# A change to a kernel

A Trainium2 kernel in Tile. Each change is traced through the code before it is run; then its result is given, and at the end why.

## The inputs

From the reference program:

~~~python
D_MODEL = 1024
BATCH = 1
SEQ = 2048
DEPTH = 1
N_META = 16
GRID_W = 64
N_HEADS = 8
N_KV_HEADS = 2
HEAD_DIM = 64
Q_BLOCK = 128
ROPE_THETA = 10000.0
ATTN_WIDTH = N_HEADS * HEAD_DIM
KV_WIDTH = N_KV_HEADS * HEAD_DIM
SSM_WIDTH = D_MODEL // 2
SSM_GROUP = 16
SSM_GROUPS = SSM_WIDTH // SSM_GROUP
SSM_STATE = 64
DT_MIN = 1e-3
DT_MAX = 1e-1
N_EXPERTS = 16
EXPERT_FF = D_MODEL
CAPACITY_FACTOR = 2
IN_WIDTH = ATTN_WIDTH + 2 * KV_WIDTH + SSM_WIDTH + 2 * D_MODEL
SPLITS = (ATTN_WIDTH,
          ATTN_WIDTH + KV_WIDTH,
          ATTN_WIDTH + 2 * KV_WIDTH,
          ATTN_WIDTH + 2 * KV_WIDTH + SSM_WIDTH,
          ATTN_WIDTH + 2 * KV_WIDTH + SSM_WIDTH + D_MODEL)
DEEPNORM_ALPHA = (2.0 * DEPTH) ** 0.25
DEEPNORM_BETA = (8.0 * DEPTH) ** -0.25
LN_EPS = 1e-5
QK_EPS = 1e-6
kernel_name = "hybrid_gqa_s5_ecmoe_encoder"
~~~

The reference program's inputs, by name, type and shape:

~~~text
x: float32 [1, 2048, 1024]
meta_tokens: float32 [16, 1024]
ln_in_g: float32 [1024]
ln_in_b: float32 [1024]
w_in: float32 [1, 1024, 3328]
q_norm_g: float32 [1, 64]
k_norm_g: float32 [1, 64]
ssm_a_re: float32 [1, 2, 32, 64]
ssm_a_im: float32 [1, 2, 32, 64]
ssm_log_dt: float32 [1, 2, 32]
ssm_b_re: float32 [1, 2, 32, 64, 16]
ssm_b_im: float32 [1, 2, 32, 64, 16]
ssm_c_re: float32 [1, 2, 32, 16, 64]
ssm_c_im: float32 [1, 2, 32, 16, 64]
ssm_d: float32 [1, 32, 16]
w_glu: float32 [1, 512, 512]
b_glu: float32 [1, 512]
w_attn_br: float32 [1, 512, 1024]
w_ssm_br: float32 [1, 512, 1024]
w_o: float32 [1, 1024, 1024]
ln1_g: float32 [1, 1024]
ln1_b: float32 [1, 1024]
w_router: float32 [1, 1024, 16]
w_gate_e: float32 [1, 16, 1024, 1024]
w_up_e: float32 [1, 16, 1024, 1024]
w_down_e: float32 [1, 16, 1024, 1024]
ln2_g: float32 [1, 1024]
ln2_b: float32 [1, 1024]
~~~

## The kernel

This version passes the check below. Parts that the changes do not touch are left out, as marked.

~~~python
import math
from contextlib import ExitStack
import numpy as np
import concourse.bass as bass
import concourse.tile as tile
from concourse import mybir
from concourse._compat import with_exitstack
F32 = mybir.dt.float32
F32R = mybir.dt.float32r
F16 = mybir.dt.float16
BF16 = mybir.dt.bfloat16
I32 = mybir.dt.int32
# ... lines 13 to 16 left out
PSUM = bass.MemoryType.PSUM
D = 1024
S = 2048
NM = 16
L = S + NM
H = 8
G = 2
HD = 64
NT = S // 128
# ... lines 26 to 30 left out
NL = 2 * T - 1
# ... lines 32 to 36 left out
def f(t):
    return t.bitcast(F32)
@with_exitstack
def kernel_body(ctx, tc, x, meta, ln_in_g, ln_in_b, w_in, q_norm_g, k_norm_g,
# ... lines 41 to 45 left out
    V, A, PE, PL, SP = nc.vector, nc.scalar, nc.tensor, nc.gpsimd, nc.sync
    ctx.enter_context(tc.manual_schedule())
    def pool(reuse_waits="tile", **kw):
        return tc.tile_pool(reuse_waits=reuse_waits, **kw)
    def dram(name, shape, dt):
        if dbg and name in dbg:
            return dbg[name]
        return nc.dram_tensor(name, shape, dt).ap()
    h_d = dram("h_d", (S, D), F32)
    ht_d = dram("ht_d", (2, 8, 128, S), F32)
    q_d = dram("q_d", (2, 4, 128, S), F32)
# ... lines 57 to 97 left out
    def phase_a(cg, start_gates):
        cr = ExitStack()
        xp = cg.enter_context(pool(name="a_x", bufs=4, side="right"))
        with ExitStack() as c:
            wq = cr.enter_context(pool(name="a_q", bufs=1, side="right"))
            xg = cr.enter_context(pool(name="a_g", bufs=2, side="right"))
            px = cr.enter_context(pool(name="a_px", bufs=1, space=PSUM, side="right"))
# ... lines 105 to 107 left out
            pt = c.enter_context(pool(name="a_pt", bufs=1, space=PSUM))
            pq = c.enter_context(pool(name="a_pq", bufs=2, space=PSUM))
# ... lines 110 to 120 left out
            WH, WL, WR = [], [], []
            for p, (c0, c1) in zip((wq, wp), cols):
                WH.append(p.tile([128, 8, c1 - c0], F32R, name="wh"))
                WL.append(p.tile([128, 8, c1 - c0], F32R, name="wl"))
            g10 = wp.tile([128, 10, 64], F32, name="g10")
            s10 = wp.tile([128, 10, 64], F32, name="s10")
            def load_w(p, m, k):
                c0, c1 = cols[m]
                WR.append(p.tile([128, c1 - c0], F32, name="wr"))
                SP.dma_start(WR[-1], w_in[0, 128 * k:128 * k + 128, c0:c1])
            def split_w(m, k, eng):
                wr = WR.pop(0)
# ... lines 133 to 137 left out
            def rope_prep(t):
                cs, sn = RC[t]
                gc, gs = (xg.tile([128, 10, 64], F32, name="gc"), xg.tile([128, 10, 64], F32, name="gs"))
                PL.tensor_tensor(gc, g10, cs[:, None, :].to_broadcast([128, 10, 64]), op=OP.mult)
                PL.tensor_tensor(gs, s10, sn[:, None, :].to_broadcast([128, 10, 64]), op=OP.mult)
# ... lines 143 to 161 left out
            def store_ht(pr):
                for i, s in enumerate(HT[pr]):
                    SP.dma_start(ht_d[i, :, :, 256 * pr:256 * pr + 256].rearrange("k p t -> p k t"), f(s))
            def qkv(t, k0, k1):
# ... lines 166 to 171 left out
                for k in range(k0, k1):
                    for c0, c1 in ((0, 512), (512, 768))[t == NT:]:
                        for i, (a, w) in enumerate(((hi, WH[0]), (lo, WH[0]), (hi, WL[0]))):
                            PE.matmul(p[:n, c0:c1], a[:, k, o:o + n], w[:, k, c0:c1],
                                      start=(k == 0 and i == 0), stop=(k == 7 and i == 2))
            def rope(t):
# ... lines 178 to 183 left out
                (SP if t < NT else PL).dma_start(v_d[r0:r0 + n], vt[:n])
# ... lines 185 to 208 left out
            def qk_trans(t, j):
                n = 128 if t < NT else NM
                t0 = 128 * t if t < NT else S
# ... lines 212 to 222 left out
                dma = SP if t < NT - 2 else PL
                for i, sb in enumerate((hi, lo)):
                    if j == 0:
                        dma.dma_start(q_d[i, :, :, t0:t0 + n].rearrange("j p t -> p j t"), f(sb))
                    else:
                        dma.dma_start(k_d[i, :, t0:t0 + n], f(sb[:, 0, :n]))
            def u_mm(pr, j):
                hi, lo = HT[pr]
                pu = pt.tile([128, 2, 256], F32, name="pu")
                for m in (2 * j, 2 * j + 1):
                    c0 = 128 * m
                    for k in range(8):
                        for i, (a, w) in enumerate(((hi, WH[1]), (lo, WH[1]), (hi, WL[1]))):
# ... lines 236 to 244 left out
            def u_meta():
                hi, lo = HT[NT // 2]
                pu = pt.tile([128, 512], F32, name="pu")
                for k in range(8):
                    for i, (a, w) in enumerate(((hi, WH[1]), (lo, WH[1]), (hi, WL[1]))):
# ... lines 250 to 253 left out
                PL.dma_start(um_d, um[:NM])
# ... lines 255 to 271 left out
                for k in range(2, 8):
                    if k > 2:
                        split_w(0, k, V)
                    qkv(0, k, k + 1)
                    qkv(1, k, k + 1)
            rp = c.enter_context(pool(name="a_r", bufs=2))
            wr = cr.enter_context(pool(name="a_wr", bufs=3, side="right"))
            for g_ap, h0, n in ((q_norm_g, 0, 8), (k_norm_g, 8, 2)):
                src = bass.AP(tensor=g_ap.tensor, offset=g_ap.offset, ap=[[0, 128], [0, n], [1, 64]])
                SP.dma_start(g10[:, h0:h0 + n, :], src)
            gv = g10.rearrange("p h (i two) -> p h i two", two=2)
            sv = s10.rearrange("p h (i two) -> p h i two", two=2)
            for two in range(2):
                PL.tensor_copy(sv[:, :, :, two], gv[:, :, :, 1 - two])
            for t in range(2):
                load_rope(t)
            for k in range(3):
                load_w(wr, 1, k)
            load(3)
            norm(2)
            ln3 = ln_ops(sm, X[3], 128, gb, bb, "a")
            for k in range(8):
                split_w(1, k, (V, PL)[k % 2])
                if k > 1:
                    next(ln3, None)
                    next(ln3, None)
                if k + 3 < 8:
                    load_w(wr, 1, k + 3)
                if k == 4:
                    load_rope(2)
                    load_rope(3)
            for t in range(2):
                SP.dma_start(h_d[128 * t:128 * t + 128], X[t])
            store_ht(0)
            gg = iter(())
            for s in range(NT + 4):
                if s + 4 <= NT:
                    load(s + 4)
                    if s + 4 < NT:
                        load_rope(s + 4)
                if s < NT:
                    rope_prep(s)
                if 1 <= s < NT:
                    trans(s + 1)
                if s == NT:
                    gg = start_gates(xp)
                    next(gg)
                if 0 <= s - 3 < NT:
                    qk_trans(s - 3, 0)
                if s > NT:
                    next(gg, None)
                if 1 < s <= NT:
                    qkv(s, 0, 3)
                if s > NT:
                    next(gg, None)
                if 0 <= s - 3 <= NT:
                    qk_trans(s - 3, 1)
                if s > NT:
                    next(gg, None)
                if 3 < s + 2 <= NT:
                    norm(s + 2)
                if 0 <= s - 1 <= NT:
                    rope(s - 1)
                if 1 < s <= NT:
                    qkv(s, 3, 8)
                if 1 <= s <= NT:
                    u_mm((s - 1) // 2, (s - 1) % 2)
                if s == NT:
                    cr.close()
                    next(gg)
                    u_meta()
        return gg
    y_d = dram("y_d", (S, 512), F32)
    NP = (NT + 2) // 2
    MC = [(0, 414), (414, 414), (828, 412), (1240, 412), (1652, 412)]
    def phase_b(c):
        kp = c.enter_context(pool(name="b_k", bufs=1))
        idr = kp.tile([128, 128], F32R, name="idr")
        V.tensor_copy(idr, idf)
        ebias = kp.tile([128, 1], F32, name="ebias")
# ... lines 352 to 357 stand in the diff
                SP.dma_start(f(K1[g][r:r + 64]), k_d[0, 64 * g:64 * g + 64])
# ... lines 359 to 376 stand in the diff
            SP.dma_start(vf[:, :NT], v_d[:S].rearrange("(t p) d -> p t d", p=128))
        def prep_v():
            V.tensor_reduce(mx, vf, axis=AX.XY, op=OP.max, apply_absolute_value=True)
            yield
            p = po.tile([128, 512], F32, name="pm", bufs=2)
            PE.transpose(p[:1, :128], mx, idf)
            m1 = kp.tile([1, 2], F32, name="vm1")
            V.tensor_reduce(m1[:, 0:1], p[:1, :128], axis=AX.X, op=OP.max)
            V.tensor_scalar(m1[:, 0:1], m1[:, 0:1], 2.0 ** -10, 1e-30, op0=OP.mult, op1=OP.max)
            V.tensor_copy(m1[:, 1:2], m1[:, 0:1])
            on = kp.tile([1, 128], F32, name="on")
            V.memset(on, 1.0)
            yield
            p2 = po.tile([128, 512], F32, name="pm", bufs=2)
            PE.matmul(p2[:, 0:2], on, m1, start=True, stop=True)
            V.tensor_copy(vinv, p2[:, 0:1])
            vs = kp.tile([128, 1], F32, name="vs")
            V.reciprocal(vs, vinv)
            vv = vf.rearrange("p t (g d) -> p t g d", g=G)
            PL.memset(v16[:, :, :, 64:65], 1.0)
            yield
            for g in range(G):
                PL.tensor_scalar(v16[:, :, g, 0:64], vv[:, :, g], vs, None, op0=OP.mult)
                V.scalar_tensor_tensor(v16[:, :, g, 65:129], vv[:, :, g], vs, v16[:, :, g, 0:64],
                                       op0=OP.mult, op1=OP.subtract)
        units = [(qb, h) for qb in range(4) for h in range(H)][:dbg.get('units', 99) if dbg else 99]
        Q, MX, P, O, Y, PS = {}, {}, {}, {}, {}, {}
# ... lines 404 to 416 stand in the diff
            p = po.tile([128, 512], F32, name="pm", bufs=2)
            PE.matmul(p[:, :w], Q[n][0][:, 128 * j:128 * j + 128], K1[units[n][1] // 4][:, k0:k0 + w],
                      start=True, stop=True)
            pend.append((n, j, c, p, w))
        def max_red():
            n, j, c, p, w = pend.pop(0)
            V.tensor_reduce(MX[n][:, j, c:c + 1], p[:, :w], axis=AX.X, op=OP.max)
        def max_fin(n):
            nm = NMT[n % 2]
            m = qp.tile([128, 4, 2], F32, name="m4")
            V.tensor_reduce(m[:, :, 0], MX[n], axis=AX.X, op=OP.max, negate=True)
            V.tensor_reduce(m[:, :, 1].bitcast(F32R), MX[n], axis=AX.X, op=OP.max)
            V.tensor_reduce(nm[:, :, 64], MX[n], axis=AX.X, op=OP.max, negate=True)
            with nc.allow_low_precision(reason="the rest of the maximum is split off in the same format"):
                V.tensor_reduce(nm[:, :, 65], m, axis=AX.X, op=OP.add)
        def max_put(n):
            nm = NMT[n % 2]
            p = po.tile([128, 4, 128], F32, name="pm", bufs=2)
            for j in range(4):
                PE.matmul(p[:, j], nm[:, j], idr, start=True, stop=True)
            A.copy(Q[n][1][64:], p[64:].rearrange("p j q -> p (j q)"))
        def scores(n, i, a):
            g = units[n][1] // 4
            w = 2 if i < NT // 2 else 1
            m = 128 if i < NT // 2 else NM
            if a >= w:
                return
            if a == 0:
                PS[n, i] = ps.tile([128, 2, 512], F32, name="pS")
            p = PS[n, i]
            k0 = 128 * (2 * i + a)
            PE.matmul(p[:m, a], K2[g][:, k0:k0 + m], Q[n][1], start=True, stop=False)
            PE.matmul(p[:m, a], K1[g][:, k0:k0 + m], Q[n][0], start=False, stop=True)
            if a < w - 1:
                return
            e = pp.tile([128, 2, 512], F32, name="pe", bufs=PR["PE"]) if w == 2 else p[:, 1:]
            hi = pp.tile([128, 2, 512], F16, name="ph", bufs=PR["PH"])
            lo = pp.tile([128, 2, 512], F16, name="pl", bufs=PR["PH"])
            A.activation(e[:m, :w], p[:m, :w], AF.Exp, bias=ebias[:m], scale=HD ** -0.5)
            P[n, i] = e, hi, lo, m, w
        PR = dict(HI=(3,),  LAG=4, LEAD=3.75, PE=7, PH=5, LOS=2,
                  PROG=("SMTM/PPP/P/M/", "SMTMPP/PP/MM/M", "SMTM//PPPP/M/M"))
        PR.update((dbg or {}).get("PR", {}))
        def split_hi(n, i, on_v):
            e, hi, lo, m, w = P[n, i]
            if on_v and i in PR["HI"]:
                V.tensor_reduce(hi[:m, :w], e[:m, :w, :, None], axis=AX.X, op=OP.max)
            if not on_v and i not in PR["HI"]:
                A.copy(hi[:m, :w], e[:m, :w])
        def split_lo(n, i):
            e, hi, lo, m, w = P[n, i]
            (PL if w == 2 else V).tensor_tensor(lo[:m, :w], e[:m, :w], hi[:m, :w], op=OP.subtract)
        def pv(n, i, part):
            g = units[n][1] // 4
            e, hi, lo, m, w = P[n, i]
            if i == 0 and part == 0:
                O[n] = [po.tile([128, 2, 130], F32, name=f"po{b}") for b in range(2)]
            for a in range(w):
                kt = 2 * i + a
                for j in range(4):
                    if (4 * a + j) * 4 // (4 * w) != part:
                        continue
                    o = O[n][j // 2][:, j % 2]
                    last = kt == NT
                    PE.matmul(o[:, 0:129], hi[:m, a, 128 * j:128 * j + 128], v16[:m, kt, g, 0:129],
                              start=(kt == 0 and j % 2 == 0), stop=False, skip_group_check=True)
                    PE.matmul(o[:, 0:65], lo[:m, a, 128 * j:128 * j + 128], v16[:m, kt, g, 0:65],
                              start=False, stop=last, skip_group_check=True)
        def pv_out(n):
            t = sm.tile([128, 2, 2, 130], F32, name="t")
            for b in range(2):
                A.copy(t[:, b, :, :129], O[n][b][:, :, :129])
            O[n] = t
        def pv_fin(n):
            qb, h = units[n]
            if h == 0:
                Y[qb] = sm.tile([128, 4, 512], F32, name="y")
            y = Y[qb]
            t = O.pop(n).rearrange("p a b d -> p (a b) d")
            r = sm.tile([128, 4], F32, name="r")
            V.reciprocal(r, t[:, :, 64])
            PL.tensor_tensor(t[:, :, 0:64], t[:, :, 0:64], t[:, :, 65:129], op=OP.add)
            PL.tensor_tensor(y[:, :, 64 * h:64 * h + 64], t[:, :, 0:64],
# ... lines 500 to 508 stand in the diff
                n, j, c = pend[0][:3]
                max_red()
# ... lines 511 to 530 stand in the diff
        A.activation(dum, ebias, AF.Exp)
        pp = c.enter_context(pool(name="b_p", bufs=3))
        sm = c.enter_context(pool(name="b_sm", bufs=2))
        c2 = ExitStack()
        ps = c2.enter_context(pool(name="b_ps", bufs=2, space=PSUM, side="right"))
        LAG, LEAD = PR["LAG"], PR["LEAD"]
        NU = len(units)
        steps = [(n, i) for n in range(NU) for i in range(NP)]
        chunks = [(n, i) for n in range(1, NU) for i in range(20)]
        NC = len(chunks)
        done = 0
        vq, pvq = [], []
        for s in range(len(steps) + LAG):
            want = min(NC, int((s + LEAD) * 20 // NP))
# ... lines 545 to 550 stand in the diff
                split_lo(*steps[s - PR["LOS"]])
            if 0 < s <= len(steps) and steps[s - 1][1] in PR["HI"]:
                vq.insert(0, lambda st=steps[s - 1]: split_hi(*st, True))
            if fin and fin[0][0] == s:
                vq.append(lambda x=fin.pop()[1]: pv_fin(x))
            if s >= LAG:
                pvq += [(*steps[s - LAG], k) for k in range(4)]
            prog = PR["PROG"][s % len(PR["PROG"])]
            if s == len(steps) + LAG - 1:
                prog = prog.replace("P", "") + "P/" * len(pvq)
            for tok in prog:
                if tok == "M" and done < want:
                    if len(pend) == 2:
                        red_all()
                    max_mm(*chunks[done])
                    done += 1
                elif tok == "S" and live:
                    scores(n, i, 0)
                elif tok == "T":
                    if live:
                        scores(n, i, 1)
                    while put:
                        max_put(put.pop())
                elif tok == "P" and pvq:
                    u, k, part = pvq.pop(0)
                    pv(u, k, part)
                    if (k, part) == (NP - 1, 3):
                        pv_out(u)
                        fin.append((s + 2, u))
                elif tok == "/":
                    red_all()
                    if vq:
                        vq.pop(0)()
            if live:
                split_hi(n, i, False)
                if i == NP - 1:
                    vq.insert(0, lambda st=steps[s]: split_lo(*st))
            if s == len(steps) - 1:
                c2.close()
            if s == len(steps) + LAG - 1:
                while vq:
                    vq.pop(0)()
            yield "tail" if s >= len(steps) else "pre" if s == len(steps) - 40 else ""
        pv_fin(fin.pop()[1])
    kf_d = dram("kf_d", (32, 16, NL * 16), F32)
    yg_d = dram("yg_d", (32, 16, T, CX), F32)
    ys_d = dram("ys_d", (2, 4, 128, S), F32)
    gt_d = dram("gt_d", (16, 128, S), F32)
    def pipe(items, every=1):
        act, items, n = [], iter(items), 0
        while True:
            if n % every == 0:
                new = next(items, None)
                if new is not None:
                    act.append(new)
                elif not act:
                    return
            n += 1
            fill = 1
            for a in list(act):
                r = next(a, act)
                if r is act:
                    act.remove(a)
                elif r is not None:
                    fill += r - 1
            yield fill
    def ssm(c):
        tb = c.enter_context(pool(name="s_t", bufs=1))
        pp = c.enter_context(pool(name="s_p", bufs=2, space=PSUM))
        DG = 64
        def tt(o, a, b, op):
            V.tensor_tensor(o, a, b, op=op)
        VA = tb.tile([128, CB + 1, 2, 32], F32, name="VA")
        PL.memset(VA[:, 0], 0.0)
        SL = 8
        NS = CX // SL
        bbar = tb.tile([128, 2, 32, 16], F32, name="bbar")
        lo_t = tb.tile([128, 2, 2, 32, T + 1], F32, name="lo_t")
        cst = tb.tile([128, 2, DG, 16], F32, name="cst")
        lt = tb.tile([128, 2, 2, 32], F32, name="lt")
# ... lines 631 to 637 left out
        def do(fn, *a, **kw):
            q.append(lambda: fn(*a, **kw))
        def flush(n):
            while q:
                for _ in range(min(n, len(q))):
                    q.pop(0)()
                yield
        with pool(name="s_i", bufs=1) as ti:
# ... lines 646 to 651 left out
            for i, src in enumerate((ssm_a_re, ssm_a_im)):
# ... lines 653 to 663 left out
            for ri, (x0, x1) in enumerate(((ssm_b_re, ssm_b_im), (ssm_b_im, ssm_b_re))):
# ... lines 665 to 710 left out
            for n in range(3):
                e = 7 - math.floor(math.log2(rest))
                v = math.floor(rest * 2.0 ** e) / 2.0 ** e
                parts.append(v)
                rest -= v
            parts.append(rest)
# ... lines 717 to 769 left out
            while n < T:
# ... lines 771 to 809 left out
        def powers():
            V.tensor_copy(pw[:, :, 0], lt.rearrange("p r d g -> p r (d g)"))
            n = 1
            while n < SL:
# ... lines 814 to 829 left out
        def load_u(k, meta):
# ... lines 831 to 834 left out
            if meta:
                PL.tensor_copy(u[:, :, :, 0], um[:, :, 4 * k:4 * k + 4])
            U[k] = u
        def make_ws(i):
# ... lines 839 to 842 left out
            PL.tensor_copy(bbar[:, d, 4 * k:4 * k + 4], ws[:, :, T - 1 if d else 0])
# ... lines 844 to 870 left out
        for i, _ in enumerate(pipe(v_item(k, d, g) for k in range(8) for d in range(2) for g in range(4))):
            if i % 4 == 3:
                next(pg, None)
# ... lines 874 to 878 left out
        kp = c1.enter_context(pool(name="s_k", bufs=1))
# ... lines 880 to 885 left out
        def k_item(k, fast):
            cl = kp.tile([128, 2, 2, T + 1, 16], F32, name="cl", bufs=5)
            CL[k] = cl
            for d in range(2):
                eng = V if fast and d else PL
                ct = kp.tile([128, 2, T + 1, 16], F32, name=f"ct{d if fast else 0}")
# ... lines 892 to 895 left out
            for g in range(2):
# ... lines 897 to 901 left out
                pk.append(p)
            yield
            for g in range(2):
                ks.append(kp.tile([16, NL, 16], F32, name="ks", bufs=2))
# ... lines 906 to 961 left out
        with pool(name="s_c", bufs=2) as sp:
            for r in scan(sp):
                next(kk, None)
# ... lines 965 to 976 left out
        def y_item(k):
# ... lines 978 to 980 left out
            mm, cl, vs = MM.pop(k), CL.pop(k), VS.pop(k)
# ... lines 982 to 1016 left out
    def glu(c, ab):
        wp = c.enter_context(pool(name="y_w", bufs=1))
        sb = c.enter_context(pool(name="y_s", bufs=2))
        pp = c.enter_context(pool(name="y_p", bufs=2, space=PSUM))
# ... lines 1021 to 1024 left out
        Y = {}
# ... lines 1026 to 1033 left out
        next(ab)
# ... lines 1035 to 1037 left out
        def item(b):
            if b < 3:
                load(b + 1)
            y = Y.pop(b)
# ... lines 1042 to 1050 left out
            for m in range(6):
# ... lines 1052 to 1055 left out
                if m < 4:
                    p[m] = pp.tile([128, 512], F32, name="pz")
                    for k in range(4):
                        for j, (w, h) in enumerate(((wh, hi), (wh, lo), (wl, hi))):
# ... lines 1060 to 1069 left out
            for i, s in enumerate((h2, l2)):
                SP.dma_start(ys_d[i, :, :, 512 * b:512 * b + 512].rearrange("k p t -> p k t"), f(s))
        yield from pipe((item(b) for b in range(4)), every=7)
    def gates(c, xp):
# ... lines 1074 to 1093 left out
        pg = c.enter_context(pool(name="g_p", bufs=2, space=PSUM, side="right"))
# ... lines 1095 to 1098 left out
        for s, group in enumerate(steps):
# ... lines 1100 to 1110 left out
        def load_h(b, k):
# ... lines 1112 to 1115 left out
            for i in range(2):
                t = hp.tile([128, 512], F32R, name="gh")
                SP.dma_start(f(t), ht_d[i, k, :, 512 * b:512 * b + 512])
                r.append(t)
# ... lines 1120 to 1134 left out
        for step, group in enumerate(steps):
            while len(ev) + len(group) > 2:
                evac(*ev.pop(0))
# ... lines 1138 to 1141 left out
            P = [pg.tile([128, 512], F32, name="pg") for _ in group]
            n = 0
            for k in range(8):
                for (i, b), p in zip(group, P):
                    wh, wl = W[i]
                    hi, lo = HB[b, k]
                    for j, (w, h) in enumerate(((wh, hi), (wh, lo), (wl, hi))):
                        PE.matmul(p, w[:, k], h, start=(k == 0 and j == 0), stop=(k == 7 and j == 2))
                        n += 1
                        if n % 4 == 0:
                            if n == 12 and ev:
                                evac(*ev.pop(0))
# ... lines 1154 to 1163 left out
    def merge(ce, c):
# ... lines 1165 to 1171 left out
        def trans_ya(t):
# ... lines 1173 to 1175 left out
            y = YR.pop(t)
# ... lines 1177 to 1186 left out
        def load_w(i):
            b, m = steps[i]
            wr = wp.tile([128, 2, 4, 128], F32, name="bwr", bufs=2)
            for br, src in enumerate((w_attn_br, w_ssm_br)):
# ... lines 1191 to 1215 left out
        pp = ce.enter_context(pool(name="m_p", bufs=2, space=PSUM, side="right"))
        def mix_mm(i, br):
# ... lines 1218 to 1220 left out
            for k in range(4):
                hi, lo = YS[b, k] if br else (YA[b][0][:, k], YA[b][1][:, k])
                for j, (w, h) in enumerate(((wh, hi), (wh, lo), (wl, hi))):
# ... lines 1224 to 1243 left out
        pq = c.enter_context(pool(name="m_q", bufs=2, space=PSUM))
        MG, HR, R, HT = {}, {}, {}, {}
        fold = sm.tile([32, 16], F32, name="fold", bufs=1)
        PL.tensor_tensor(fold, idf[:32, :16], idf[:32, 16:32], op=OP.add)
        def mix_out(i):
# ... lines 1249 to 1251 left out
            gt = GT.pop(i)
# ... lines 1253 to 1266 left out
        def split_wo(k):
            c = slice(512 * (k % 2), 512 * (k % 2) + 512)
            A.copy(woh[:, k // 2, c], WO[k])
            PL.tensor_tensor(wol[:, k // 2, c], WO[k], f(woh[:, k // 2, c]), op=OP.subtract)
# ... lines 1271 to 1274 left out
        def out_proj(t, k0, k1, cs=(0, 512)):
# ... lines 1276 to 1280 left out
            for k in range(k0, k1):
                for c0 in cs:
                    for j, (a, w) in enumerate(((mh, woh), (ml, woh), (mh, wol))):
                        PE.matmul(p[c0 // 512], a[:, k, o:o + 128], w[:, k, c0:c0 + 512],
                                  start=(k == 0 and j == 0), stop=(k == 7 and j == 2))
        def ln1(t):
            h = HR[t]
            for j, p in enumerate(R.pop(t)):
# ... lines 1289 to 1292 left out
        def trans(t, j, now=True):
# ... lines 1294 to 1307 left out
            if j:
                A.mul(h, h, ALPHA)
                SP.dma_start(acc_d[128 * t:128 * t + 128], HR.pop(t))
        RT = {}
        def router(t):
            hi, lo = HT.pop(t)
# ... lines 1314 to 1321 left out
        def router_out(t):
            p, r = RT.pop(t)
            PE.matmul(p[:, 1, :16], r, fold, start=True, stop=True, skip_group_check=True)
            A.copy(lg[:, t], p[:, 1, :16])
        def softmax(t0, t1):
            x, y, n = lg[:, t0:t1], rowm[:, t0:t1], (t1 - t0) // 2
            V.tensor_reduce(y, x, axis=AX.X, op=OP.max)
            V.tensor_tensor(x, x, y[:, :, None].to_broadcast([128, t1 - t0, E]), op=OP.subtract)
# ... lines 1330 to 1332 left out
            V.tensor_tensor(af[:, :, t0 // 2:t1 // 2].rearrange("p q s e -> p s q e"),
# ... lines 1334 to 1336 left out
        def last_tile(t, late):
# ... lines 1338 to 1341 left out
            for j in range(2):
                c0 = 512 * j
                for k in range(0, 8, 2):
                    out_proj(t, k, k + 2, (c0,))
                    if late:
                        late.pop(0)()
# ... lines 1348 to 1354 left out
            for j in range(2):
# ... lines 1356 to 1360 left out
                los.append(trans(t, j, False))
# ... lines 1362 to 1370 left out
        for i, (b, m) in enumerate(steps):
# ... lines 1372 to 1394 left out
            if late:
                late.pop(0)()
# ... lines 1397 to 1406 left out
            for t in range(4 * b, 4 * b + 4):
# ... lines 1408 to 1412 left out
                for k0 in (0, 2, 4, 6):
                    out_proj(t, k0, k0 + 2)
                    if late and (k0 > 2 or len(late) > 4):
                        late.pop(0)()
# ... lines 1417 to 1429 left out
    def topk(af, pos, inf, bl, lw, fill):
        with ExitStack() as c:
# ... lines 1432 to 1434 left out
            pp = c.enter_context(pool(name="k_p", bufs=1, space=PSUM))
            lb = sb.tile([128, 128], F16, name="lb")
            PL.tensor_tensor(lb, lw, bl, op=OP.subtract)
            rad = sb.tile([128, 3], F32, name="rad")
            PL.iota(rad, pattern=[[1, 3]], base=1, channel_multiplier=0, allow_small_or_imprecise_dtypes=True)
            f1 = sb.tile([128, 3], F32, name="f1")
            PL.tensor_scalar(f1, rad, float(4 ** 6), -0.5, op0=OP.mult, op1=OP.add)
            f2 = sb.tile([128, 3], F32, name="f2")
            PL.tensor_scalar(f2, rad, float(4 ** 7), -32768.5, op0=OP.mult, op1=OP.add)
            most = sb.tile([128, 3], F32, name="most")
            PL.memset(most[:, 0:2], float(S - CAP))
            PL.memset(most[:, 2:3], float(S - 2 * CAP))
            ones = sb.tile([128, 256], F32, name="ones")
            PL.memset(ones, 1.0)
# ... lines 1449 to 1471 left out
            for i in range(3):
                o = af16.rearrange("p (s q) e i -> p s q e i", q=2)[:, :, :, :, i]
                PL.tensor_copy(o, av if i == 0 else rv)
                if i < 2:
                    PL.tensor_tensor(rv, av if i == 0 else rv, o, op=OP.subtract)
            def search(first, x, bits, off, scale, extra=()):
# ... lines 1478 to 1480 left out
                for r in range(bits // 2 - 1, -1, -1):
                    u = float(4 ** r)
                    cnt = it.tile([128, 3], F16, name="cnt3", bufs=8)
                    sgn = it.tile([128, 256], BF16, name="sgn", bufs=4)
                    A.activation(sgn, x, AF.Sign, bias=cand[:, 2:3], scale=-1.0, accum_out=cnt[:, 2:3])
                    next(fill, None)
# ... lines 1487 to 1502 left out
                    if extra:
                        extra.pop(0)()
# ... lines 1505 to 1518 left out
            cnt = it.tile([128, 4], F16, name="cnt")
# ... lines 1520 to 1527 left out
            e01 = sb.tile([128, 128], F16, name="e01")
# ... lines 1529 to 1538 left out
            c2 = it.tile([128, 4], F16, name="cnt")
# ... lines 1540 to 1542 left out
            po = pp.tile([128, 4], F32, name="pd", bufs=2)
            PE.matmul(po[:, 0:2], lw, c2[:, 0:2], start=True, stop=True)
            off = it.tile([128, 1], F32, name="off")
            V.tensor_copy(off, po[:, 0:1])
# ... lines 1547 to 1552 left out
    def experts(c, pos, inf):
        c.enter_context(pool(name="e_pad", bufs=1)).tile([128, 24], F32, name="skew")
# ... lines 1555 to 1574 left out
        def first_split():
            for j in range(3):
# ... lines 1577 to 1580 left out
                lows.append(lambda wl=wl, wr=wr, wh=wh: V.tensor_tensor(wl, wr, f(wh), op=OP.subtract))
# ... lines 1582 to 1587 left out
        c.enter_context(pool(name="e_skew", bufs=1)).tile([128, 16], F32, name="skew")
        xp = c.enter_context(pool(name="e_x", bufs=2))
        sm = c.enter_context(pool(name="e_m", bufs=2))
        pp = c.enter_context(pool(name="e_p", bufs=2, space=PSUM))
        slot = sm.tile([128, CAP], BF16, name="slot", bufs=1)
        PL.iota(slot, pattern=[[1, CAP]], base=1, channel_multiplier=0, allow_small_or_imprecise_dtypes=True)
        OH = {}
        def one_hot(e, t0, t1):
            for t in range(t0, t1):
# ... lines 1597 to 1600 left out
        def pick(e):
            pi = pp.tile([128, 2, 6], F32, name="pi", bufs=1)
            for t in range(NT):
                oh = OH.pop((e, t))
# ... lines 1605 to 1608 left out
        def pick_out(e, pi):
# ... lines 1610 to 1625 left out
            for h in range(2):
                x = xp.tile([128, D], F32, name="xg")
                PL.indirect_dma_start(out=x, out_offset=None, in_=h1_d,
                                      in_offset=bass.IndirectOffsetOnAxis(ap=ix[:, h:h + 1], axis=0))
                X[e].append(x)
# ... lines 1631 to 1644 left out
        def gate_up(e, i, ft):
# ... lines 1646 to 1649 left out
            for gu in range(2):
                wh, wl = W[12 * e + 2 * i + gu]
                for k in range(8):
                    cs_ = slice(128 * ft, 128 * ft + 128)
                    for j, (w, x) in enumerate(((wh, hi), (wh, lo), (wl, hi))):
# ... lines 1655 to 1668 left out
        Y, ST = {}, {}
        def down(e, i, h):
# ... lines 1671 to 1676 left out
            for k in range(8):
                for j, (a, w) in enumerate(((hh, wh), (hl, wh), (hh, wl))):
# ... lines 1679 to 1697 left out
        def scatter(e, h):
            PL.indirect_dma_start(out=acc_d, out_offset=bass.IndirectOffsetOnAxis(ap=IDX[e][0][:, h:h + 1], axis=0),
# ... lines 1700 to 1703 left out
        def acc_rows(e):
            AC[e] = []
            ye = xp.tile([128, 2, D], F32, name="ye", bufs=1) if e == E - 1 else None
            for h in range(2):
                x = fp.tile([128, D], F32, name="fa", bufs=2) if ye is None else ye[:, h]
                PL.indirect_dma_start(out=x, out_offset=None, in_=acc_d,
                                      in_offset=bass.IndirectOffsetOnAxis(ap=IDX[e][0][:, h:h + 1], axis=0))
                AC[e].append(x)
# ... lines 1712 to 1728 left out
        def norm(xs):
# ... lines 1730 to 1732 left out
            for j, x in enumerate(xs):
# ... lines 1734 to 1737 left out
            for j, x in enumerate(xs):
# ... lines 1739 to 1743 left out
            for j, x in enumerate(xs):
# ... lines 1745 to 1748 left out
        def put_rows(e, h):
            PL.indirect_dma_start(out=out[0], out_offset=bass.IndirectOffsetOnAxis(ap=IO[e][:, h:h + 1], axis=0),
                                  in_=AC[e][h], in_offset=None)
        def finish():
# ... lines 1753 to 1763 left out
            def base(t):
                for n, _ in enumerate(norm([xs[t], xs[t + 1]])):
# ... lines 1766 to 1769 left out
                for i in range(2):
                    SP.dma_start(outs[t + i], xs.pop(t + i))
            yield from pipe((base(t) for t in range(0, NT, 2)), every=MO[3])
        def redo(e, wait):
# ... lines 1774 to 1776 left out
            for n, _ in enumerate(norm(AC[e])):
# ... lines 1778 to 1782 left out
        def step(e, s):
            if (e, s) == (E0, 0):
                sides.append(finish())
            if E0 < e < E - 1 and s == MO[0]:
                sides.append(redo(e - 1, MO[1]))
            if (e, s) == (E - 1, 1):
                acc_rows(e)
                sides.append(redo(e - 1, MO[2]))
            for _ in range(2 if (e, s) >= (E - 1, 10) else 1):
                for g in sides:
                    next(g, None)
# ... lines 1794 to 1799 left out
        pick_out(0, pi)
        lows.pop(0)()
        lows.pop(0)()
        for i in range(4):
            trans_out(0, i, trans(0, i))
        lows.pop(0)()
        nj = len(jobs)
        def ahead(j):
            if j + 3 < nj:
                load_w(j + 3)
            if 0 < j < nj - 2:
                split_w(j + 2)
        post, post2 = [], []
        def run(q):
            while q:
                q.pop(0)()
        for e in range(E):
            more = e + 1 < E
            for i in range(4):
                for ft in range(2):
                    run(post)
                    ahead(12 * e + 2 * i + ft)
                    run(post2)
                    if e == 0 and i < 2:
                        one_hot(1, 4 * (2 * i + ft), 4 * (2 * i + ft + 1))
                    p = gate_up(e, i, ft)
                    def fin(p=p, i=i, ft=ft):
                        sg = act(p)
                        post2.append(lambda: act_out(e, i, ft, sg))
                    post.append(fin)
                    if more and (i, ft) == ((0, 0) if e else (2, 0)):
                        pi = pick(e + 1)
                        post.append(lambda: pick_out(e + 1, pi))
                    if more and i == 3:
                        for m in (2 * ft, 2 * ft + 1):
                            p = trans(e + 1, m)
                            post2.append(lambda m=m, p=p: trans_out(e + 1, m, p))
                    if e and (i, ft) == (0, 0):
                        post.append(lambda: scatter(e - 1, 1))
                    if e >= E0:
                        step(e, 2 * i + ft)
            seq = [(i, h) for i in range(4) for h in range(2)]
            if not more:
                seq[4:] = [(2, 0), (3, 0), (2, 1), (3, 1)]
            for n, (i, h) in enumerate(seq):
                    run(post)
                    if i == 0:
                        run(post2)
                    if h == 0:
                        ahead(12 * e + 8 + i)
                    if e + 2 < E:
                        one_hot(e + 2, 2 * n, 2 * n + 2)
                    p = down(e, i, h)
                    if (e, i, h) == (E - 1, 0, 0):
                        A.activation(dum, eps_ln, AF.Sqrt)
                    post.append(lambda e=e, i=i, h=h, p=p: down_out(e, i, h, p))
                    if e >= E0:
                        step(e, 8 + n)
            if more:
                post.append(lambda e=e: scatter(e, 0))
        for g in sides:
            for _ in g:
                pass
        put_rows(E - 1, 0)
        run(post)
    if only == 'b':
        with ExitStack() as c:
            for _ in phase_b(c):
                pass
        return
    cg = ExitStack()
    gg = phase_a(cg, lambda xp: gates(cg, xp))
    if stop <= 1:
        return
    with cg:
        def drive(ph):
            for r in ph:
                if r == "main":
                    break
                for _ in range(1 if r is None else r):
# ... lines 1880 to 1890 stand in the diff
    if stop <= 2:
        return
    mg = merge(ce, cm)
    for r in ab:
        if r:
            next(mg)
    cb.close()
    keep = ctx.enter_context(pool(name="keep", bufs=1))
    lg = keep.tile([128, NT, E], F32, name="lg")
    rowm = keep.tile([128, NT], F32, name="rowm")
    af = keep.tile([128, 2, 8, E], F32, name="af")
    if stop <= 3:
        return
    for _ in mg:
        pass
    cm.close()
    ce.close()
    if stop <= 4:
        return
    keep2 = ctx.enter_context(pool(name="keep2", bufs=1))
    bl = keep2.tile([128, 128], F16, name="bl")
    SP.dma_start(bl, blk)
    lw = keep2.tile([128, 128], F16, name="lw")
    SP.dma_start(lw, low)
    pos = keep2.tile([128, 2, 128], F32, name="pos")
    inf = keep2.tile([128, NT, E, 6], BF16, name="inf")
    PL.iota(inf[:, :, :, 3], pattern=[[0, NT], [0, E]], base=0, channel_multiplier=1,
            allow_small_or_imprecise_dtypes=True)
    PL.iota(inf[:, :, :, 4], pattern=[[1, NT], [0, E]], base=0, channel_multiplier=0,
            allow_small_or_imprecise_dtypes=True)
    PL.memset(inf[:, :, :, 5], 0.0)
    with ExitStack() as c:
        ex = experts(c, pos, inf)
        topk(af, pos, inf, bl, lw, next(ex))
        for _ in ex:
            pass
_INS = ['x', 'meta_tokens', 'ln_in_g', 'ln_in_b', 'w_in', 'q_norm_g', 'k_norm_g', 'ssm_a_re', 'ssm_a_im', 'ssm_log_dt', 'ssm_b_re', 'ssm_b_im', 'ssm_c_re', 'ssm_c_im', 'ssm_d', 'w_glu', 'b_glu', 'w_attn_br', 'w_ssm_br', 'w_o', 'ln1_g', 'ln1_b', 'w_router', 'w_gate_e', 'w_up_e', 'w_down_e', 'ln2_g', 'ln2_b', 'blk', 'low', 'ident', 'rope_c', 'rope_s']
_OUTS = [((1, 2048, 1024), 'float32')]
def _consts():
    r = np.arange(128)
    half = HD // 2
    inv = (10000.0 ** (-np.arange(0, half, 2, dtype=np.float64) / half)).astype(np.float32)
    t = np.arange(S)
    row, col = (t // 64).astype(np.float32), (t % 64).astype(np.float32)
    ang = np.concatenate([row[:, None] * inv, col[:, None] * inv], -1).astype(np.float64)
    cos, sin = np.cos(ang).astype(np.float32), np.sin(ang).astype(np.float32)
    order = lambda a: np.ascontiguousarray(a.reshape(S // T, T, HD).transpose(1, 0, 2).reshape(S, HD))
    same = r[:, None] % 16 == r % 16
    return {
        "ident": np.eye(128, dtype=np.float32),
        "blk": same.astype(np.float16),
        "low": (same & (r[:, None] < r)).astype(np.float16),
        "rope_c": order(np.repeat(cos, 2, axis=1)),
        "rope_s": order(np.stack([-sin, sin], -1).reshape(S, HD)),
    }
def kernel(**inputs):
    import concourse.bacc as _bacc
    import concourse.tile as _tile
    from concourse import mybir as _mybir
    from concourse.bass_utils import run_bass_kernel_spmd as _run
    nc = _bacc.Bacc("TRN2", target_bir_lowering=False, num_devices=1)
    inputs = dict(inputs)
    inputs.update(_consts())
    inputs["meta_tokens"] = inputs["meta_tokens"][::-1]
    arrays, args = {}, []
    for name in _INS:
        a = np.ascontiguousarray(inputs[name])
        arrays[f"in_{name}_dram"] = a
        args.append(nc.dram_tensor(f"in_{name}_dram", a.shape, _mybir.dt.from_np(a.dtype), kind="ExternalInput").ap())
    for i, (shape, dtype) in enumerate(_OUTS):
        dt = _mybir.dt.from_np(np.dtype(dtype))
        args.append(nc.dram_tensor(f"out_{i}_dram", shape, dt, kind="ExternalOutput").ap())
    with _tile.TileContext(nc) as tc:
        kernel_body(tc, *args)
    r = _run(nc, [arrays], core_ids=[0])
    return r.results[0]["out_0_dram"]
~~~

## The check

Each version is built for the chip and then run in the instruction-level simulator with its race detector on. The run must end, and the outputs must be finite and agree with the reference within bounds. A version can fail by a data race, a semaphore race, a deadlock, NaN or inf, wrong values, a read of memory that it has not written, or a refusal by the build. The simulator fills memory that was never written with NaN and refuses most reads of bytes that still belong to an earlier tile. Tile gives a tile its slot at its first write; tiles of one tag take their slots in the order in which the code first writes them, while other ready work may be reordered; a deadlock over slots is found when the kernel is built.

## Change 1, to the kernel above

~~~diff
--- before.py
+++ after.py
@@ -352,6 +352,8 @@
         V.memset(ebias, 9.0 * math.log(2.0))
         K1 = [kp.tile([128, L], F32R, name=f"k1_{g}") for g in range(G)]
         K2 = [kp.tile([128, L], F32R, name=f"k2_{g}") for g in range(G)]
+        qp = c.enter_context(pool(name="b_q", bufs=2))
+        po = c.enter_context(pool(name="b_po", bufs=1, space=PSUM))
         yield
         for g in range(G):
             for r in (0, 64):
@@ -359,18 +361,7 @@
             SP.dma_start(f(K2[g][:64]), k_d[1, 64 * g:64 * g + 64])
             PL.memset(f(K2[g][64:]), 0.0)
             PL.memset(f(K2[g][64:66]), 1.0)
-        yield
-        kp = c.enter_context(pool(name="b_v", bufs=1))
-        qp = c.enter_context(pool(name="b_q", bufs=2))
-        po = c.enter_context(pool(name="b_po", bufs=1, space=PSUM))
         NMT = []
-        for i in range(2):
-            t = kp.tile([128, 4, 128], F32R, name=f"nm{i}")
-            PL.memset(f(t), 0.0)
-            NMT.append(t)
-        v16 = kp.tile([128, NT + 1, G, 130], F16, name="v16")
-        vf = kp.tile([128, NT + 1, 128], F32, name="vf")
-        mx = kp.tile([128, 1], F32, name="vmx")
         def load_v():
             V.memset(vf[:, NT], 0.0)
             SP.dma_start(vf[:NM, NT], v_d[S:])
@@ -404,13 +395,16 @@
         def load_q(n):
             qb, h = units[n]
             q1 = qp.tile([128, 512], F32R, name="q1", bufs=3)
-            q2 = qp.tile([128, 512], F32R, name="q2", bufs=3)
             r, t0 = 64 * (h % 2), 512 * qb
             for i in range(2):
                 SP.dma_start(f(q1[64 * i:64 * i + 64]), q_d[i, h // 2, r:r + 64, t0:t0 + 512])
-            SP.dma_start(f(q2[:64]), q_d[0, h // 2, r:r + 64, t0:t0 + 512])
-            Q[n] = q1, q2
+            Q[n] = [q1]
             MX[n] = qp.tile([128, 4, 5], F32, name="mx")
+        def load_q2(n):
+            qb, h = units[n]
+            q2 = qp.tile([128, 512], F32R, name="q2")
+            SP.dma_start(f(q2[:64]), q_d[0, h // 2, 64 * (h % 2):64 * (h % 2) + 64, 512 * qb:512 * qb + 512])
+            Q[n].append(q2)
         def max_mm(n, i):
             j, c = divmod(i, 5)
             k0, w = MC[c]
@@ -500,9 +494,7 @@
                              r[:, :, None].to_broadcast([128, 4, 64]), op=OP.mult)
             if h == H - 1:
                 PL.dma_start(y_d[512 * qb:512 * qb + 512].rearrange("(j p) d -> p j d", p=128), y)
-        load_v()
         load_q(0)
-        load_q(1)
         pend, fin, put = [], [], []
         def red_all():
             while pend:
@@ -511,20 +503,36 @@
                 if (j, c) == (3, 4):
                     max_fin(n)
                     put.append(n)
-        yield 12
-        pv_ops = prep_v()
-        next(pv_ops)
+        yield
         for i in range(20):
             max_mm(0, i)
             if i:
                 max_red()
             if i % 2:
-                yield
-            if i in (4, 9):
-                next(pv_ops)
-        red_all()
+                yield "max"
+        max_red()
+        yield "glu"
+        kp = c.enter_context(pool(name="b_v", bufs=1))
+        for i in range(2):
+            t = kp.tile([128, 4, 128], F32R, name=f"nm{i}")
+            PL.memset(f(t), 0.0)
+            NMT.append(t)
+        v16 = kp.tile([128, NT + 1, G, 130], F16, name="v16")
+        vf = kp.tile([128, NT + 1, 128], F32, name="vf")
+        mx = kp.tile([128, 1], F32, name="vmx")
+        load_v()
+        load_q2(0)
+        load_q(1)
+        yield 4
+        max_fin(0)
+        yield 4
+        pv_ops = prep_v()
+        next(pv_ops)
+        max_put(0)
+        yield 4
+        next(pv_ops)
         yield 2
-        max_put(put.pop())
+        next(pv_ops)
         for _ in pv_ops:
             pass
         yield "main"
@@ -545,6 +553,8 @@
             live = s < len(steps)
             if live:
                 n, i = steps[s]
+                if i == 0 and n + 1 < NU:
+                    load_q2(n + 1)
                 if i == 0 and n + 2 < NU:
                     load_q(n + 2)
             if 0 <= s - PR["LOS"] < len(steps) and steps[s - PR["LOS"]][1] < NP - 1:
@@ -1880,11 +1890,20 @@
                     next(gg, None)
         with ExitStack() as c:
             drive(ssm(c))
+        def with_max(ph, ab):
+            r = None
+            for n, x in enumerate(ph):
+                if n > 14 and r != "glu":
+                    r = next(ab)
+                yield x
+            while r != "glu":
+                r = next(ab)
+                yield
         cb, ce, cm = ExitStack(), ExitStack(), ExitStack()
         ab = phase_b(cb)
         next(ab)
         with ExitStack() as c:
-            drive(glu(c, ab))
+            drive(with_max(glu(c, ab), ab))
         drive(ab)
         for _ in gg:
             pass
~~~

### Trace

1. The diff, hunk by hunk.
 - Hunk 1: pools `b_q` (SBUF) and `b_po` (PSUM) open before the first `yield`.
 - Hunk 2: the second `yield`, pool `b_v`, the `nm` tiles, `v16`, `vf` and `mx` leave this place.
 - Hunk 3: `q2` moves from `load_q` to `load_q2`, bufs 3 to 2; `Q[n]` becomes a list.
 - Hunk 4: `load_v()` and `load_q(1)` leave.
 - Hunk 5: the maxima of unit 0 yield "max", then "glu"; `b_v`, its tiles and loads follow, then `max_fin(0)`, `prep_v` and `max_put(0)`.
 - Hunk 6: `load_q2(n + 1)` at each unit's first step.
 - Hunk 7: `with_max` interleaves `ab` with `glu`.

2. Generator order. `ab = phase_b(cb); next(ab)` stops after `po` opens. Inside `glu`, its own `next(ab)` runs the K1/K2 loads, the definitions and `load_q(0)`, then stops at the bare `yield`. That happens on the second pull of `ph`, before n = 1. From n = 15, `r = next(ab)` enters the loop of 20. Odd i yield "max": i = 1, 3, ..., 19, ten times; the eleventh resume gives "glu". If `glu` ends early, the `while` finishes the job.

3. Could a string reach `range(1 if r is None else r)` in `drive`? `with_max` forwards only `x` from `glu` (fill counts) and bare None. After "glu", `drive(ab)` sees 4, 4, 4, 2 and "main", where it breaks. No string other than "main" arrives there.

4. Names under late binding. `max_mm` reads `Q`, `units`, `K1`, `MC`, `po` and `pend`, all bound before the bare `yield`. `load_v` and `prep_v` read `vf`, `mx`, `v16` and `kp`; `kp` is rebound to `b_v` before either is called. `NMT` is empty until hunk 5 fills it; its first reader is `max_fin(0)`, after both appends. `vinv` is defined in neither the old nor the new phase_b text, so moving blocks inside phase_b does not remove it.

5. Trips of unit 0's maxima. i = 0: `max_mm`, pend 1. i = 1: pend 2, then `max_red`, pend 1. i = 10: the same. i = 19: pend 2 to 1; the final `max_red()` makes 0. `pm` has two slots: the third tile (i = 2) takes the slot of i = 0, whose reduction was written at i = 1. Each later tile likewise follows its slot's last reader in program order. All 20 columns of `MX[0]` (4 by 5) are written before `max_fin(0)`.

6. Does unit 0 still get its finish once? `red_all` used to call `max_fin` and fill `put`; the new loop uses only `max_red`. `max_fin(0)` and `max_put(0)` are called explicitly and `put` stays empty, so "T" at step 0 issues no second put. `max_fin(0)` writes columns 64 and 65 of `nm` after the Pool memset of the same tile, a dependency on one tile that Tile orders.

7. `prep_v` has three yields. The new code calls `next(pv_ops)` three times, then exhausts it: the reduction; transpose and scalars; matmul and reciprocal; final conversions. `load_v()` is written before the first call. The `pm` tiles run `max_put(0)`, transpose, matmul: each is read by an instruction written before its slot is wanted again. `max_put(0)` reads `Q[0][1]`, appended by `load_q2(0)`.

8. `q2` with two slots. At (n, 0), `load_q2(n + 1)` takes the slot of q2(n-1). Its last readers are the matmuls of `scores(n - 1, 8)`, written in the preceding step; `pv` does not read Q. At n = 0, q2(1) takes the unused slot. At n = 30, q2(31) follows the scores of unit 29; at n = 31 the test `n + 1 < NU` fails.
 Is the slot's upper half written in time? Unit n+1 needs `want` = 20(n+1): (s + 3.75)*20//9 reaches 20 at s = 6, so `max_put(1)` comes at step 6 or later, while `load_q2(1)` is at step 0. For later units the load is at 9n and the put around 9n + 6 to 9n + 8. DMA fills partitions 0 to 63 and ScalarE 64 to 127, so the score matmul reads a whole tile.
 Does `Q[n + 1]` exist at the append? `load_q(n + 2)` runs at (n, 0), so Q[n+1] came from (n-1, 0), and Q[1] came from hunk 5.

9. Could the SP queue stall in a cycle? At (n, 0) the q2 load waits for `scores(n - 1, 8)`, which needs q1, q2 and `max_put` of unit n-1, all earlier on every queue. All new waits point backwards in program order.

10. Pool nesting. `b_k`, `b_q` and `b_po` open in `cb` before `glu` opens `y_*` in `c`. `b_v` opens only on the resume after "glu", when `c` has closed. Left-side order holds.

11. PSUM banks during `glu`. `b_po`: pm 2, po0 1, po1 1 (2*130*4 = 1040 bytes, padded to a bank), 4 banks. `g_p` with `pg`: 2. `y_p` with `pz`: 2. That makes 8 of 8, with all of them on different banks, so PE writing `pm` beside a `pz` reader is no collision; the Trainium skill's PSUM page names same bank and quadrant as the condition. Another tag in `y_p` would exceed 8, but its 4 by 4 tiling of a 512-wide weight shows only `pz`; lines 1042-1069 are partly left out. In the main loop `b_po` 4 and `b_ps` 2*2 give 8 as before.

12. SBUF. `b_q` adds q1 3*2048 + q2 2*2048 = 10240 bytes plus `mx` and `m4` during `glu`; the `glu` and gates totals cannot be formed. In the main loop b_q shrinks by 2048 bytes.

13. Operands: the new instructions are an HWDGE load into SBUF without cast (F32 view), and moved SP loads and VectorE, ScalarE, PE and Pool operations with unchanged operands; Pool touches only SBUF.

14. Weighing. No fault follows from the printed lines. The riskiest new access is the DMA into the second slot of `q2` at (n, 0), closed by `scores(n - 1, 8)` standing one step earlier. The remaining doubt is space during `glu`: PSUM exactly full and SBUF up by about 10 KiB. The forecast is a pass, with a build refusal as the likeliest alternative.

Verdict before the run: it passes the check (chance of passing: 77 in 100).

### Result

The version passed the check. It also gave the right result on a Trainium2 chip.

## Why change 1 passed

A near version deadlocked:

~~~text
DeadlockException: Deadlock detected!
Tile q2_16653 (needed by I-16656, InstDMACopy from kernel.py::402) is waiting for a slot of tag 'q2' (without tag= or offset=, a tile's tag is its name) of pool 'b_q' (bufs=2); all of that tag's slots are held by q2_16016, q2_16335.
Tile pm_16947 (needed by I-16948, InstMatmult from kernel.py::409) is waiting for a slot of tag 'pm' (without tag= or offset=, a tile's tag is its name) of pool 'b_po' (bufs=2); all of that tag's slots are held by pm_16909, pm_16917.
If the tiles on a line above must be live at the same time, raise bufs= for their tag or give some of them another tag.
  line 1976, in kernel: with _tile.TileContext(nc) as tc:
~~~

From that version to this one:

~~~diff
--- before.py
+++ after.py
@@ -396,11 +396,14 @@
             qb, h = units[n]
             q1 = qp.tile([128, 512], F32R, name="q1", bufs=3)
-            q2 = qp.tile([128, 512], F32R, name="q2")
             r, t0 = 64 * (h % 2), 512 * qb
             for i in range(2):
                 SP.dma_start(f(q1[64 * i:64 * i + 64]), q_d[i, h // 2, r:r + 64, t0:t0 + 512])
-            SP.dma_start(f(q2[:64]), q_d[0, h // 2, r:r + 64, t0:t0 + 512])
-            Q[n] = q1, q2
+            Q[n] = [q1]
             MX[n] = qp.tile([128, 4, 5], F32, name="mx")
+        def load_q2(n):
+            qb, h = units[n]
+            q2 = qp.tile([128, 512], F32R, name="q2")
+            SP.dma_start(f(q2[:64]), q_d[0, h // 2, 64 * (h % 2):64 * (h % 2) + 64, 512 * qb:512 * qb + 512])
+            Q[n].append(q2)
         def max_mm(n, i):
             j, c = divmod(i, 5)
@@ -519,4 +522,5 @@
         mx = kp.tile([128, 1], F32, name="vmx")
         load_v()
+        load_q2(0)
         load_q(1)
         yield 4
@@ -550,4 +554,6 @@
             if live:
                 n, i = steps[s]
+                if i == 0 and n + 1 < NU:
+                    load_q2(n + 1)
                 if i == 0 and n + 2 < NU:
                     load_q(n + 2)
~~~

The easiest place to break was the two-slot `q2`. In step (n, 0), `load_q2(n + 1)` takes the slot of unit n-1. That slot's last readers, the matmuls of `scores(n - 1, 8)`, are written one step earlier, so the load waits only on work already written. Before the change, `bufs=3` gave `load_q(n + 2)` the same slot, that of unit n-1.

The near version kept the load in `load_q(n + 2)` but with two slots. It therefore wanted the slot of unit n, whose nine score steps are all written after the load. The message shows this: q2_16653 waits while q2_16016 and q2_16335 hold both slots. The ids lie 319 and 318 apart, about one unit of the main loop, so the three are likely consecutive units.

pm_16947 comes 294 ids after q2_16653, so likely late in that same unit, ahead of the last score step in PE's written order. What kept the two held `pm` tiles from being released is not named, and the printed code does not show it.

The rule is from the message: a tile waits until a slot of its tag is released. The code supplies the order. `load_q2(0)` and the append at (n, 0) keep `Q[n][1]` defined before `max_put` and `scores`.

The trace in hindsight. Step 8 decided it: it placed each `q2` load after `scores(n - 1, 8)` and checked both ends, n = 0 and n = 31. Step 9 drew the matching conclusion about waits on the SP queue.



Step 4 leaves the definition of `vinv` to lines outside phase_b that are left out. Step 11 takes `pz` as the only tag of `y_p` with part of `glu` left out, and step 12 could form no SBUF total for that phase. The build that passed settles both space doubts, and the chip run agrees with the value check.

To carry over. When a tile's `bufs` is cut in a prefetching loop, find which older tile's slot each load takes and check that this tile's last reader is written before the load, or at least waits, directly or through other work, for nothing written behind the load on its queue. Here, when `q2` was cut from three to two, the load was moved from two units ahead to one.
